# A change to a kernel

A Trainium2 kernel in Tile for eight cores. Each change is traced through the code before it is run; then its result is given, and at the end why.

## The inputs

From the reference program:

~~~python
D_MODEL = 1024
BATCH = 1
SEQ = 2048
DEPTH = 2
N_META = 16
BLOCK = 128
META_PAD = BLOCK - N_META
HEAD_DIM = 64
ROPE_THETA = 10000.0
NORM_EPS = 1e-6
NEG_INF = -1e30
SWA_HEADS = D_MODEL // (2 * HEAD_DIM)
SWA_KV_HEADS = SWA_HEADS // 4
SWA_GROUP = SWA_HEADS // SWA_KV_HEADS
SWA_WINDOW = 128
SWA_WIDTH = SWA_HEADS * HEAD_DIM
SWA_KV_WIDTH = SWA_KV_HEADS * HEAD_DIM
CONV_CHANNELS = D_MODEL // 2
CONV_WIDTH = 31
CONV_LN_EPS = 1e-5
SB_HEADS = D_MODEL // HEAD_DIM
SB_WIDTH = SB_HEADS * HEAD_DIM
AB_SPLITS = (SWA_WIDTH, SWA_KV_WIDTH, SWA_KV_WIDTH, SWA_WIDTH, 2 * CONV_CHANNELS, CONV_CHANNELS)
AB_IN = sum(AB_SPLITS)
AB_MIX = SWA_WIDTH + CONV_CHANNELS
SB_SPLITS = (SB_WIDTH, SB_WIDTH, SB_WIDTH, SB_WIDTH)
SB_IN = sum(SB_SPLITS)
N_EVEN = (DEPTH + 1) // 2
N_ODD = DEPTH // 2
kernel_name = "hybrid_swa_conformer_stickbreaking_trunk"
_drawn_inputs = setup_float32
def setup_float32(seed: int = 0) -> dict:
    key = jax.random.key(0)
    ks = jax.random.split(key, 16)
    f32 = jnp.float32
    nrm = lambda k, s: jax.random.normal(k, s, dtype=f32)
    return {
        "x": nrm(ks[0], (BATCH, SEQ, D_MODEL)),
        "meta_tokens": nrm(ks[1], (N_META, D_MODEL)),
        "ab_pre_norm": 1.0 + 0.05 * nrm(ks[2], (N_EVEN, D_MODEL)),
        "ab_w_in": nrm(ks[3], (N_EVEN, D_MODEL, AB_IN)) * D_MODEL ** -0.5,
        "ab_sinks": nrm(ks[4], (N_EVEN, SWA_HEADS)),
        "ab_conv_w": nrm(ks[5], (N_EVEN, CONV_WIDTH, CONV_CHANNELS)) * CONV_WIDTH ** -0.5,
        "ab_conv_b": 0.02 * nrm(ks[6], (N_EVEN, CONV_CHANNELS)),
        "ab_conv_ln_g": 1.0 + 0.05 * nrm(ks[7], (N_EVEN, CONV_CHANNELS)),
        "ab_conv_ln_b": 0.02 * nrm(ks[8], (N_EVEN, CONV_CHANNELS)),
        "ab_w_pw2": nrm(ks[9], (N_EVEN, CONV_CHANNELS, CONV_CHANNELS)) * CONV_CHANNELS ** -0.5,
        "ab_w_out": nrm(ks[10], (N_EVEN, AB_MIX, D_MODEL)) * AB_MIX ** -0.5,
        "ab_post_norm": 1.0 + 0.05 * nrm(ks[11], (N_EVEN, D_MODEL)),
        "sb_pre_norm": 1.0 + 0.05 * nrm(ks[12], (N_ODD, D_MODEL)),
        "sb_w_in": nrm(ks[13], (N_ODD, D_MODEL, SB_IN)) * D_MODEL ** -0.5,
        "sb_w_out": nrm(ks[14], (N_ODD, SB_WIDTH, D_MODEL)) * SB_WIDTH ** -0.5,
        "sb_post_norm": 1.0 + 0.05 * nrm(ks[15], (N_ODD, D_MODEL)),
    }
def setup_float32(seed=0):
    import zlib
    import numpy as np
    out = dict(_drawn_inputs(seed))
    spreads = {}
    factors = {'ab_sinks': 8.0, 'ab_conv_ln_b': 3.337}
    for name, (base, spread) in spreads.items():
        noise = np.random.default_rng([zlib.crc32(name.encode()), seed]).standard_normal(out[name].shape)
        drawn = base * np.exp(spread * noise) if base else spread * noise
        out[name] = __import__('jax').numpy.asarray(drawn.astype(out[name].dtype))
    for name, factor in factors.items():
        out[name] = (out[name] * factor).astype(out[name].dtype)
    return out
def setup_inputs():
    return {k: jnp.asarray(v).astype(jnp.bfloat16) for k, v in setup_float32(0).items()}
~~~

## The kernel

This version passes the check below.

~~~python
import numpy as np
import ml_dtypes
import concourse.bass as bass
import concourse.tile as tile
from concourse import mybir
from concourse.kernels.custom_comms.mesh import tile_mesh_allgather_device
from concourse.libnrt import PhysicalAddress
from concourse.replica_groups import get_dma_mask_from_physical, logical_to_physical_core_id
F32 = mybir.dt.float32
BF = mybir.dt.bfloat16
I32 = mybir.dt.int32
ACT = mybir.ActivationFunctionType
ALU = mybir.AluOpType
AX = mybir.AxisListType
GROUPS = [list(range(8))]
NEG = -1e30
def input_shard_spec():
    return {}
def _consts():
    bf = ml_dtypes.bfloat16
    half = 32
    inv = 10000.0 ** (-np.arange(half, dtype=np.float64) / half)
    rope = np.zeros((8, 128, 2, 400), np.float32)
    for r in range(8):
        pos = np.concatenate([16 + 256 * r - 128 + np.arange(384), np.arange(16)]).astype(np.float64)
        ang = inv[:, None] * pos[None, :]
        rope[r, :, 0] = np.tile(np.cos(ang), (4, 1))
        rope[r, :, 1] = np.tile(np.sin(ang), (4, 1))
    rot = np.zeros((128, 128), np.float32)
    for h in range(2):
        for i in range(32):
            rot[64 * h + i, 64 * h + 32 + i] = -1.0
            rot[64 * h + 32 + i, 64 * h + i] = 1.0
    qi = np.arange(128)[:, None]
    kj = np.arange(128)[None, :]
    m0 = np.zeros((8, 128, 2, 272), np.float32)
    m0[:, :, :, 16:144] = np.where(kj > qi, 0.0, NEG)[None, :, None]
    m0[:, :, :, 144:272] = np.where(kj <= qi, 0.0, NEG)[None, :, None]
    m0[0, :, 0, 16:144] = NEG
    mm = np.where(np.arange(16)[None, :] <= np.arange(16)[:, None], 0.0, NEG).astype(np.float32)
    pad = np.zeros((8, 128, 256), np.float32)
    for row in (0, 64):
        pad[0, row, 0:112] = -60000.0
        pad[0, row, 128:240] = -60000.0
    flag = np.zeros((8, 128, 2), np.float32)
    flag[1:, :, 0] = 1.0
    flag[0, :, 1] = 1.0
    cmask = np.zeros((128, 32), np.float32)
    cmask[np.arange(128), np.arange(128) % 32] = 0.5
    packa = np.zeros((128, 304), np.float32)
    packa[:, 0:128] = np.eye(128)
    packa[:, 128:256] = rot.T
    packa[:, 256:288] = cmask
    packa[0:16, 288:304] = mm
    packb = np.concatenate([rope.reshape(8, 128, 800), m0.reshape(8, 128, 544), flag, pad[:, :, 0:128]], axis=2)
    return dict(packa=packa.astype(bf), packb=packb.astype(bf))
def _peer(arm, rank):
    phys = logical_to_physical_core_id(arm.logical - arm.logical % 8 + rank)
    return PhysicalAddress.from_phys(phys), get_dma_mask_from_physical(arm.pa.phys, phys)
def _engines_from(arm, rank):
    phys = logical_to_physical_core_id(arm.logical - arm.logical % 8 + rank)
    return bin(get_dma_mask_from_physical(phys, arm.pa.phys)).count("1")
def kernel(tc, ins, outs):
    nc = tc.nc
    out = outs[0]
    C = _consts()
    cd = {k: nc.inline_tensor(v, name="k_" + k) for k, v in C.items()}
    pid = nc.partition_id()
    x = ins["x"]
    POOL, SP = mybir.EngineType.Pool, mybir.EngineType.SP
    gath_in = nc.dram_tensor("gath_in", [128, 2176], BF)
    gath = nc.dram_tensor("gath", [8, 128, 2176], BF)
    cwdram = nc.dram_tensor("cwdram", [4, 8, 512], BF)
    ubd = [nc.dram_tensor("ubd%d" % j, [256, 336], BF) for j in range(2)]
    og1 = nc.dram_tensor("og1", [8, 128, 1024], BF)
    import contextlib
    with contextlib.ExitStack() as st:
        cpool = st.enter_context(tc.sbuf_pool(name="const", bufs=1))
        keep = st.enter_context(tc.sbuf_pool(name="keep", bufs=1))
        psA = st.enter_context(tc.psum_pool(name="psA", bufs=2))
        psB = st.enter_context(tc.psum_pool(name="psB", bufs=1))
        psT = st.enter_context(tc.psum_pool(name="psT", bufs=1))
        xin = keep.tile([128, 3, 1024], BF, name="xin")
        xm = keep.tile([16, 1024], BF, name="xm")
        hstart = (pid * 256 + 1920) % 2048
        nc.sync.dma_start(out=xin[:, 1, :], in_=x[0, bass.ds(pid * 256, 128), :])
        nc.sync.dma_start(out=xin[:, 2, :], in_=x[0, bass.ds(pid * 256 + 128, 128), :])
        nc.sync.dma_start(out=xin[:, 0, :], in_=x[0, bass.ds(hstart, 128), :])
        packa = cpool.tile([128, 304], BF, name="packa")
        nc.scalar.dma_start(out=packa[:], in_=cd["packa"][:, :])
        ident, rotT, cmask, mm = packa[:, 0:128], packa[:, 128:256], packa[:, 256:288], packa[0:16, 288:304]
        vecs = cpool.tile([28, 128], BF, name="vecs")
        vl = [("ab_pre_norm", 8), ("ab_conv_b", 4), ("ab_conv_ln_g", 4), ("ab_conv_ln_b", 4), ("sb_pre_norm", 8)]
        vo = [0, 8, 12, 16, 20]
        nc.scalar.dma_start(out=vecs[0:8, :], in_=ins["ab_pre_norm"][0, :].rearrange("(c p) -> c p", p=128))
        nc.scalar.dma_start(out=xm[:], in_=ins["meta_tokens"][:, :])
        sink = cpool.tile([128, 8], BF, name="sink")
        nc.scalar.dma_start(out=sink[:], in_=ins["ab_sinks"][0, :].partition_broadcast(128))
        w_in_d = ins["ab_w_in"][0].rearrange("(c p) n -> p c n", p=128)
        l0 = contextlib.ExitStack()
        w0 = l0.enter_context(tc.sbuf_pool(name="w0", bufs=1))
        lw = contextlib.ExitStack()
        win = lw.enter_context(tc.sbuf_pool(name="win", bufs=1, side="right"))
        wq = win.tile([128, 8, 768], BF, name="wq")
        wglu = win.tile([128, 8, 1024], BF, name="wglu")
        wga = win.tile([128, 8, 512], BF, name="wga")
        wgb = win.tile([128, 8, 512], BF, name="wgb")
        packb = cpool.tile([128, 1474], BF, name="packb")
        nc.sync.dma_start(out=packb[:], in_=cd["packb"][bass.ds(pid, 1)].rearrange("o p a -> (o p) a"))
        rope = packb[:, 0:800].rearrange("p (a t) -> p a t", a=2)
        m0 = packb[:, 800:1344].rearrange("p (a t) -> p a t", a=2)
        pad = packb[:, 1346:1474]
        nc.sync.dma_start(out=wq[:], in_=w_in_d[:, :, 0:768])
        nc.sync.dma_start(out=wglu[:], in_=w_in_d[:, :, 1280:2304])
        cwr = cpool.tile([128, 4, 32], BF, name="cwr")
        nc.sync.dma_start(out=wga[:], in_=w_in_d[:, :, 768:1280])
        nc.sync.dma_start(out=wgb[:], in_=w_in_d[:, :, 2304:2816])
        wpw = w0.tile([128, 4, 512], BF, name="wpw")
        wo0 = w0.tile([128, 8, 1024], BF, name="wo0")
        gpost = cpool.tile([128, 2, 1024], BF, name="gpost")
        w1d = ins["sb_w_in"][0].rearrange("(c p) n -> p c n", p=128)
        mhalf = cpool.tile([128, 4], F32, name="mhalf")
        nc.gpsimd.memset(mhalf[:], -0.5)
        onesb = cpool.tile([128, 128], BF, name="onesb")
        nc.vector.memset(onesb[:], 1.0)
        onesf = cpool.tile([128, 128], F32, name="onesf")
        identf = cpool.tile([128, 128], F32, name="identf")
        flag = cpool.tile([128, 2], F32, name="flag")
        kT1 = keep.tile([128, 3, 8, 128], BF, name="kT1")
        v1 = keep.tile([128, 3, 1024], BF, name="v1")
        mt = keep.tile([128, 8, 128], BF, name="mt")
        vec = cpool.tile([128, 28], F32, name="vec")
        GAB, CB, LG, LB, GSB = 0, 8, 12, 16, 20
        def rstd_of(dst, ss, n, p=128):
            t = keep.tile([128, 4], F32, name="rs_tmp", tag="rs_tmp", bufs=4)
            nc.vector.tensor_scalar(t[:p, :n], ss, 1.0 / 1024, 1e-6, ALU.mult, ALU.add)
            nc.gpsimd.tensor_tensor(dst, t[:p, :n], mhalf[:p, :n], ALU.pow)
        a0 = l0.enter_context(tc.sbuf_pool(name="a0", bufs=1))
        hnT = a0.tile([128, 8, 400], BF, name="hnT")
        sq = a0.tile([128, 1024], BF, name="sq")
        ss0 = a0.tile([128, 4], F32, name="ss0")
        rs0 = a0.tile([128, 4], F32, name="rs0")
        nc.vector.memset(ss0[:], 1.0)
        def proj(ps, w, col, t0, t1, rhs=hnT):
            for c in range(8):
                nc.tensor.matmul(ps, w(c, col), rhs[:, c, t0:t1], start=(c == 0), stop=(c == 7))
        def w_lin(t):
            return lambda c, col: t[:, c, col:col + 128]
        qT = a0.tile([128, 4, 272], BF, name="qT")
        kT = a0.tile([128, 2, 400], BF, name="kT")
        def rope_out(dst, ps, t0, t1, n):
            qb = a0.tile([128, 400], BF, name="qb", tag="qb", bufs=2)
            nc.scalar.copy(qb[:, :n], ps)
            ps2 = psB.tile([128, 512], F32, name="ps2", tag="b")
            nc.tensor.matmul(ps2[:, :n], rotT, qb[:, :n], start=True, stop=True)
            t1_ = a0.tile([128, 400], BF, name="r1", tag="r1", bufs=2)
            t2_ = a0.tile([128, 400], BF, name="r2", tag="r2", bufs=2)
            nc.vector.tensor_tensor(t1_[:, :n], qb[:, :n], rope[:, 0, t0:t1], ALU.mult)
            nc.vector.tensor_tensor(t2_[:, :n], ps2[:, :n], rope[:, 1, t0:t1], ALU.mult)
            nc.vector.tensor_tensor(dst, t1_[:, :n], t2_[:, :n], ALU.add)
        ub = a0.tile([128, 4, 336], BF, name="ub")
        nc.vector.memset(ub[:, :, 286:316], 0.0)
        nc.vector.memset(ub[:, :, 332:336], 0.0)
        xs4 = a0.tile([128, 16, 330], BF, name="xs4")
        def f_q(i):
            ps = psA.tile([128, 512], F32, name="psq", tag="a")
            proj(ps[:, :272], w_lin(wq), 128 * i, 128, 400)
            rope_out(qT[:, i, :], ps[:, :272], 128, 400, 272)
        v0 = a0.tile([128, 4, 128], BF, name="v0")
        wkd = a0.tile([128, 8, 2, 2, 64], BF, name="wkd")
        xt = [(xin[:, 1, :], 128, 128), (xin[:, 2, :], 128, 256), (xm[:], 16, 384), (xin[:, 0, :], 128, 0)]
        ET = mybir.EngineType
        with tc.manual_schedule(engines={ET.PE, ET.DVE, ET.Pool, ET.Activation, ET.SP}):
            vps = psT.tile([128, 152], BF, name="vps", tag="t")
            nc.tensor.transpose(vps[:, 0:8], vecs[0:8, :], ident[0:8, 0:8])
            nc.vector.tensor_copy(vec[:, 0:8], vps[:, 0:8])
            for i, (t, p, c0) in enumerate(xt):
                nc.scalar.activation(sq[:p, :], t, ACT.Square, accum_out=ss0[:p, i:i + 1])
                rstd_of(rs0[:p, i:i + 1], ss0[:p, i:i + 1], 1, p)
            def x_out(i, tp):
                t, p, c0 = xt[i]
                nc.vector.tensor_tensor(hnT[:, 0:5, c0:c0 + p], tp[:, 0:5, :p], vec[:, GAB:GAB + 5].unsqueeze(2).to_broadcast([128, 5, p]), ALU.mult)
                for c in range(5, 8):
                    nc.scalar.activation(hnT[:, c, c0:c0 + p], tp[:, c, :p], ACT.Copy, scale=vec[:, GAB + c:GAB + c + 1])
            prev = None
            for i, (t, p, c0) in enumerate(xt):
                xn = a0.tile([128, 1024], BF, name="xn", tag="xn", bufs=2)
                nc.vector.tensor_scalar(xn[:p, :], t, rs0[:p, i:i + 1], None, ALU.mult)
                tp = psA.tile([128, 8, 128], BF, name="tp", tag="a")
                for c in range(8):
                    nc.tensor.transpose(tp[:, c, :p], xn[:p, 128 * c:128 * c + 128], ident[:p, :p])
                if prev:
                    x_out(i - 1, prev)
                prev = tp
            x_out(3, prev)
            nc.gpsimd.tensor_copy(wkd[:, :, :, 0, :], wq[:, :, 512:640].rearrange("p c (k d) -> p c k d", k=2))
            nc.vector.tensor_copy(wkd[:, :, :, 1, :], wq[:, :, 512:640].rearrange("p c (k d) -> p c k d", k=2))
            f_q(0)
            for k in range(2):
                ps = psA.tile([128, 512], F32, name="psk", tag="a")
                proj(ps[:, :400], lambda c, kk: wkd[:, c, kk].rearrange("p a d -> p (a d)"), k, 0, 400)
                rope_out(kT[:, k, :], ps[:, :400], 0, 400, 400)
            ps = psA.tile([128, 512], F32, name="psv", tag="a")
            for t in range(4):
                p = 128 if t < 3 else 16
                for c in range(8):
                    nc.tensor.matmul(ps[:p, 128 * t:128 * t + 128], hnT[:, c, 128 * t:128 * t + p], wq[:, c, 640:768], start=(c == 0), stop=(c == 7))
            nc.scalar.copy(v0[:, 0:3, :], ps[:, 0:384].rearrange("p (t d) -> p t d", t=3))
            nc.scalar.copy(v0[:16, 3, :], ps[:16, 384:512])
            for o, (k, n) in list(zip(vo, vl))[1:]:
                nc.scalar.dma_start(out=vecs[o:o + n, :], in_=ins[k][0, :].rearrange("(c p) -> c p", p=128))
            nc.scalar.dma_start(out=cwdram[:, 0:7, :], in_=ins["ab_conv_w"][0, 0:28].rearrange("(q s) c -> s q c", s=4))
            nc.scalar.dma_start(out=cwdram[0:3, 7, :], in_=ins["ab_conv_w"][0, 28:31])
            nc.scalar.dma_start(out=cwdram[3:4, 7, :], in_=ins["ab_conv_w"][0, 30:31])
            nc.sync.dma_start(out=wpw[:], in_=ins["ab_w_pw2"][0].rearrange("(c p) n -> p c n", p=128))
            nc.sync.dma_start(out=cwr[:], in_=cwdram[:, :, :].rearrange("s q (g c) -> (q g) s c", c=32))
            nc.sync.dma_start(out=wo0[:], in_=ins["ab_w_out"][0].rearrange("(c p) n -> p c n", p=128))
            for j, k in enumerate(("ab_post_norm", "sb_post_norm")):
                nc.sync.dma_start(out=gpost[:, j, :], in_=ins[k][0, :].partition_broadcast(128))
            nc.gpsimd.memset(onesf[:], 1.0)
            nc.gpsimd.memset(kT1[:, 0], 0.0)
            nc.gpsimd.memset(v1[:, 0], 0.0)
            nc.gpsimd.memset(mt[:], 0.0)
            nc.gpsimd.tensor_copy(identf[:], ident)
            nc.gpsimd.tensor_copy(flag[:], packb[:, 1344:1346])
        def f_vec():
            vps = psT.tile([128, 152], BF, name="vps", tag="t")
            nc.tensor.transpose(vps[:, 0:28], vecs[:], ident[0:28, 0:28])
            nc.vector.tensor_copy(vec[:, 8:28], vps[:, 8:28])
        def f_glu(i):
            psb = psA.tile([128, 512], F32, name="psgb", tag="a")
            proj(psb[:, :302], w_lin(wglu), 512 + 128 * i, 98, 400)
            tb = a0.tile([128, 302], BF, name="tb", tag="tb", bufs=2)
            nc.scalar.activation(tb[:], psb[:, :302], ACT.Tanh, scale=0.5)
            psa = psA.tile([128, 512], F32, name="psga", tag="a")
            proj(psa[:, :302], w_lin(wglu), 128 * i, 98, 400)
            nc.vector.scalar_tensor_tensor(ub[:, i, 0:286], tb[:, 0:286], 1.0, psa[:, 0:286], ALU.add, ALU.mult)
            nc.vector.scalar_tensor_tensor(ub[:, i, 316:332], tb[:, 286:302], 1.0, psa[:, 286:302], ALU.add, ALU.mult)
            if i % 2 == 1:
                j = i - 1
                nc.vector.tensor_scalar(ub[:, j:j + 2, 0:30], ub[:, j:j + 2, 0:30], flag[:, 0:1], None, ALU.mult)
                nc.vector.scalar_tensor_tensor(ub[:, j:j + 2, 14:30], ub[:, j:j + 2, 316:332], flag[:, 1:2], ub[:, j:j + 2, 14:30], ALU.mult, ALU.add)
                ud = ubd[j // 2]
                nc.sync.dma_start(out=ud[:, :].rearrange("(i p) t -> p i t", p=128), in_=ub[:, j:j + 2, :])
                for s in range(4):
                    nc.sync.dma_start(out=xs4[32 * s:32 * s + 32, 4 * j:4 * j + 8, :], in_=ud[:, s:s + 330].rearrange("(g c) t -> c g t", c=32))
        ga = a0.tile([128, 4, 272], BF, name="ga")
        gb = a0.tile([128, 4, 272], BF, name="gb")
        def f_gate(w, g, i):
            ps = psA.tile([128, 512], F32, name="psg", tag="a")
            proj(ps[:, :272], w_lin(w), 128 * i, 128, 400)
            tg = a0.tile([128, 272], BF, name="tg", tag="tg", bufs=2)
            nc.scalar.activation(tg[:], ps[:, :272], ACT.Tanh, scale=0.5)
            nc.vector.scalar_tensor_tensor(g[:, i, :], tg[:], 1.0, ps[:, :272], ALU.add, ALU.mult)
        mixT = a0.tile([128, 8, 272], BF, name="mixT")
        nsink = cpool.tile([128, 8], F32, name="nsink")
        nc.vector.tensor_scalar(nsink[:], sink[:], -1.0, None, ALU.mult)
        state = {}
        def at_a(i, qb):
            kv = i // 2
            np_ = 128 if qb < 2 else 16
            nk = 272 if qb < 2 else 16
            q0 = 128 * qb
            sc = psB.tile([128, 2, 512], F32, name="sc", tag="b2", bufs=2)
            for h in range(2):
                r = slice(64 * h, 64 * h + 64)
                nc.tensor.matmul(sc[:np_, h, 0:16], qT[r, i, q0:q0 + np_], kT[r, kv, 384:400], start=True, stop=(qb < 2), skip_group_check=True)
                if qb < 2:
                    nc.tensor.matmul(sc[:, h, 16:272], qT[r, i, q0:q0 + 128], kT[r, kv, q0:q0 + 256], start=True, stop=False, skip_group_check=True)
            for h in range(2):
                if qb < 2:
                    nc.tensor.matmul(sc[:, h, 16:272], ident, m0[:, qb, 16:272], start=False, stop=True, skip_group_check=True)
                else:
                    nc.tensor.matmul(sc[:16, h, 0:16], ident[0:16, 0:16], mm, start=False, stop=True, skip_group_check=True)
            nm = a0.tile([128, 2], F32, name="nm", tag="nm", bufs=3)
            nc.vector.tensor_reduce(nm[:np_], sc[:np_, :, 0:nk], AX.X, ALU.max, negate=True)
            m_ = a0.tile([128, 2], F32, name="m_", tag="m_", bufs=3)
            ns = nsink[:np_, 2 * i:2 * i + 2]
            nc.vector.scalar_tensor_tensor(m_[:np_], nm[:np_], 0.125, ns, ALU.mult, ALU.min)
            p_ = a0.tile([128, 2, 272], BF, name="p_", tag="p_", bufs=3)
            rsum = a0.tile([128, 4], F32, name="rsum", tag="rsum", bufs=3)
            dsk = a0.tile([128, 2], F32, name="dsk", tag="dsk", bufs=3)
            nc.vector.tensor_tensor(dsk[:np_], m_[:np_], ns, ALU.subtract)
            for h in range(2):
                nc.scalar.activation(p_[:np_, h, 0:nk], sc[:np_, h, 0:nk], ACT.Exp, bias=m_[:np_, h:h + 1], scale=0.125, accum_out=rsum[:np_, h:h + 1])
            nc.scalar.activation(rsum[:np_, 2:4], dsk[:np_], ACT.Exp)
            nc.vector.tensor_tensor(dsk[:np_], rsum[:np_, 0:2], rsum[:np_, 2:4], ALU.add)
            rd = a0.tile([128, 2], F32, name="rd", tag="rd", bufs=3)
            nc.vector.reciprocal(rd[:np_], dsk[:np_])
            for h in range(2):
                nc.vector.tensor_scalar(p_[:np_, h, 0:nk], p_[:np_, h, 0:nk], rd[:np_, h:h + 1], None, ALU.mult)
            state[i, qb] = p_
        def at_b(i, qb):
            p_ = state[i, qb]
            np_ = 128 if qb < 2 else 16
            tp = psT.tile([128, 2, 3, 128], BF, name="tpp", tag="t")
            pT = a0.tile([128, 2, 3, 128], BF, name="pT", tag="pT", bufs=2)
            for h in range(2):
                nc.tensor.transpose(tp[:16, h, 0, :np_], p_[:np_, h, 0:16], ident[:np_, :np_])
                if qb < 2:
                    nc.tensor.transpose(tp[:, h, 1, :], p_[:, h, 16:144], ident)
                    nc.tensor.transpose(tp[:, h, 2, :], p_[:, h, 144:272], ident)
            nc.scalar.copy(pT[:16, :, 0, :np_], tp[:16, :, 0, :np_])
            if qb < 2:
                nc.vector.tensor_copy(pT[:, :, 1:3, :], tp[:, :, 1:3, :])
            state[i, qb] = pT
        def at_c(i, qb):
            pT = state.pop((i, qb))
            vr = slice(64 * (i // 2), 64 * (i // 2) + 64)
            np_ = 128 if qb < 2 else 16
            q0 = 128 * qb
            o = psB.tile([128, 512], F32, name="o0", tag="b")
            for h in range(2):
                r = slice(64 * h, 64 * h + 64)
                nc.tensor.matmul(o[r, 0:np_], v0[0:16, 3, vr], pT[:16, h, 0, :np_], start=True, stop=(qb == 2))
                if qb < 2:
                    nc.tensor.matmul(o[r, 0:128], v0[:, qb, vr], pT[:, h, 1, :], start=False, stop=False)
                    nc.tensor.matmul(o[r, 0:128], v0[:, qb + 1, vr], pT[:, h, 2, :], start=False, stop=True)
            nc.vector.scalar_tensor_tensor(mixT[:, i, q0:q0 + np_], o[:, 0:np_], 0.5, ga[:, i, q0:q0 + np_], ALU.mult, ALU.mult)
        yb = a0.tile([128, 4, 272], BF, name="yb")
        cws = a0.tile([128, 8, 16], F32, name="cws")
        cwd = a0.tile([128, 16, 8, 32], BF, name="cwd")
        def f_cw():
            tpw = psT.tile([128, 128], BF, name="tpw", tag="t")
            nc.tensor.transpose(tpw[:], cwr[:].rearrange("p s c -> p (s c)"), ident)
            nc.scalar.copy(cws[:].rearrange("p q g -> p (q g)"), tpw[:])
            nc.gpsimd.memset(cws[96:128, 7, :], 0.0)
        def f_cwd(i):
            nc.gpsimd.tensor_tensor(
                cwd[:, 4 * i:4 * i + 4],
                cmask.unsqueeze(1).unsqueeze(1).to_broadcast([128, 4, 8, 32]),
                cws[:].rearrange("p q g -> p g q")[:, 4 * i:4 * i + 4].unsqueeze(3).to_broadcast([128, 4, 8, 32]), ALU.mult)
        def f_conv(i):
            ps = psA.tile([128, 512], F32, name="psc", tag="a")
            for q in range(8):
                for g in range(4):
                    nc.tensor.matmul(ps[32 * g:32 * g + 32, :302], cwd[:, 4 * i + g, q, :], xs4[:, 4 * i + g, 4 * q:4 * q + 302], start=(q == 0), stop=(q == 7), skip_group_check=True, tile_position=(0, 32 * g))
            nc.scalar.activation(yb[:, i, 0:256], ps[:, 0:256], ACT.Identity, bias=vec[:, CB + i:CB + i + 1])
            nc.scalar.activation(yb[:, i, 256:272], ps[:, 286:302], ACT.Identity, bias=vec[:, CB + i:CB + i + 1])
        mean = a0.tile([128, 272], BF, name="mean")
        xc = a0.tile([128, 4, 272], BF, name="xc")
        sqc = a0.tile([128, 4, 272], BF, name="sqc")
        c2 = a0.tile([128, 4, 272], BF, name="c2")
        def f_ln1():
            mps = psA.tile([128, 512], F32, name="mps", tag="a")
            for i in range(4):
                nc.tensor.matmul(mps[:, :272], onesb[:], yb[:, i, :], start=(i == 0), stop=(i == 3))
            nc.scalar.activation(mean[:], mps[:, :272], ACT.Copy, scale=1.0 / 512)
            nc.vector.tensor_tensor(xc[:], yb[:], mean[:].unsqueeze(1).to_broadcast([128, 4, 272]), ALU.subtract)
            nc.vector.tensor_tensor(sqc[:], xc[:], xc[:], ALU.mult)
        def f_ln2():
            vps2 = psB.tile([128, 512], F32, name="vps2", tag="b")
            for t in range(3):
                p = 128 if t < 2 else 16
                for i in range(4):
                    nc.tensor.matmul(vps2[:p, t:t + 1], sqc[:, i, 128 * t:128 * t + p], onesb[:, 0:1], start=(i == 0), stop=(i == 3))
            var = a0.tile([128, 4], F32, name="var")
            nc.gpsimd.memset(var[:], 1.0)
            nc.vector.tensor_scalar(var[:, 0:2], vps2[:, 0:2], 1.0 / 512, 1e-5, ALU.mult, ALU.add)
            nc.vector.tensor_scalar(var[:16, 2:3], vps2[:16, 2:3], 1.0 / 512, 1e-5, ALU.mult, ALU.add)
            rv = a0.tile([128, 4], F32, name="rv")
            nc.gpsimd.tensor_tensor(rv[:, 0:3], var[:, 0:3], mhalf[:, 0:3], ALU.pow)
            rb = psA.tile([128, 512], F32, name="rb", tag="a")
            for t in range(3):
                p = 128 if t < 2 else 16
                dg = a0.tile([128, 128], F32, name="dg", tag="dg", bufs=2)
                nc.vector.tensor_scalar(dg[:p, :p], identf[:p, :p], rv[:p, t:t + 1], None, ALU.mult)
                nc.tensor.matmul(rb[:, 128 * t:128 * t + p], onesf[:p, :], dg[:p, :p], start=True, stop=True)
            state["rb"] = rb
        def f_ln3():
            rb = state["rb"]
            nc.vector.tensor_tensor(xc[:], xc[:], rb[:, 0:272].unsqueeze(1).to_broadcast([128, 4, 272]), ALU.mult)
            for i in range(4):
                nc.vector.tensor_scalar(xc[:, i, :], xc[:, i, :], vec[:, LG + i:LG + i + 1], vec[:, LB + i:LB + i + 1], ALU.mult, ALU.add)
            for i in range(2):
                nc.scalar.activation(sqc[:, 2 * i:2 * i + 2], xc[:, 2 * i:2 * i + 2], ACT.Tanh, scale=0.5)
                nc.vector.scalar_tensor_tensor(c2[:, 2 * i:2 * i + 2], sqc[:, 2 * i:2 * i + 2], 1.0, xc[:, 2 * i:2 * i + 2], ALU.add, ALU.mult)
        def f_ln4():
            for j in range(4):
                ps = psA.tile([128, 512], F32, name="psp", tag="a")
                for i in range(4):
                    nc.tensor.matmul(ps[:, :272], wpw[:, i, 128 * j:128 * j + 128], c2[:, i, :], start=(i == 0), stop=(i == 3))
                nc.vector.scalar_tensor_tensor(mixT[:, 4 + j, :], ps[:, :272], 0.25, gb[:, j, :], ALU.mult, ALU.mult)
        ys = {}
        def wout0(t, cs):
            p = 128 if t < 2 else 16
            if t not in ys:
                ys[t] = psB.tile([128, 2, 512], F32, name="y", tag="b2", bufs=2)
            for n in range(2):
                for c in cs:
                    nc.tensor.matmul(ys[t][:p, n, :], mixT[:, c, 128 * t:128 * t + p], wo0[:, c, 512 * n:512 * n + 512], start=(c == 0), stop=(c == 7), skip_group_check=True)
        units = [(i, qb) for i in range(4) for qb in (0, 1, 2)]
        F = lambda f, *a: (lambda: f(*a))
        plan = {
            0: [F(f_glu, 0), F(f_q, 1)], 1: [F(f_glu, 1), F(f_gate, wga, ga, 0)], 2: [F(f_glu, 2), F(f_q, 2)], 3: [F(f_glu, 3)],
            4: [F(f_gate, wga, ga, 1), F(f_q, 3)], 5: [F(f_conv, 0)], 6: [F(f_conv, 1), F(f_gate, wga, ga, 2)], 7: [F(f_conv, 2)], 8: [F(f_conv, 3), F(f_gate, wga, ga, 3)],
            9: [F(f_ln1), F(f_gate, wgb, gb, 0)], 10: [F(f_gate, wgb, gb, 1)], 11: [F(f_ln2), F(f_gate, wgb, gb, 2)],
            12: [F(f_ln3), F(f_gate, wgb, gb, 3)],
        }
        with tc.manual_schedule(engines={mybir.EngineType.PE}):
            for n in range(len(units) + 3):
                todo = plan.get(n, [])
                if n < len(units):
                    at_a(*units[n])
                if n == 2:
                    f_vec()
                    f_cw()
                    for i in range(4):
                        f_cwd(i)
                for f in todo[0:1]:
                    f()
                if 2 <= n <= len(units) + 1:
                    at_b(*units[n - 2])
                for f in todo[1:]:
                    f()
                if n >= 3:
                    at_c(*units[n - 3])
        lw.close()
        wl1 = st.enter_context(tc.sbuf_pool(name="wl1", bufs=1, side="right", reuse_waits="tile"))
        w1 = [wl1.tile([128, 8, 1024], BF, name="w1_%d" % j) for j in range(3)]
        for j in (1, 0, 2):
            nc.sync.dma_start(out=w1[j][:], in_=w1d[:, :, 1024 * j:1024 * (j + 1)])
        wout0(1, range(4))
        f_ln4()
        wout0(0, range(4))
        h1 = keep.tile([128, 2, 1024], F32, name="h1")
        h1nT = keep.tile([128, 8, 272], BF, name="h1nT")
        st1 = keep.tile([128, 16], F32, name="st1")
        hds = {}
        def n_a(t):
            p = 128 if t < 2 else 16
            y = ys[t][:p].rearrange("p a b -> p (a b)")
            sqt = a0.tile([128, 1024], BF, name="sqt", tag="sqt", bufs=2)
            nc.scalar.activation(sqt[:p], y, ACT.Square, accum_out=st1[:p, 4 * t:4 * t + 1])
            rstd_of(st1[:p, 4 * t + 1:4 * t + 2], st1[:p, 4 * t:4 * t + 1], 1, p)
        def n_b(t):
            p = 128 if t < 2 else 16
            y = ys[t][:p].rearrange("p a b -> p (a b)")
            yg = a0.tile([128, 1024], F32, name="yg", tag="yg", bufs=2)
            nc.vector.scalar_tensor_tensor(yg[:p], y, st1[:p, 4 * t + 1:4 * t + 2], gpost[:p, 0, :], ALU.mult, ALU.mult)
            xs = xin[:, 1 + t, :] if t < 2 else xm[:]
            if t < 2:
                hd = h1[:, t, :]
            else:
                hm = a0.tile([16, 1024], F32, name="hm")
                hd = hm[:]
            nc.vector.tensor_tensor(hd, yg[:p], xs, ALU.add)
            hds[t] = hd
            sqt = a0.tile([128, 1024], BF, name="sqt", tag="sqt", bufs=2)
            nc.scalar.activation(sqt[:p], hd, ACT.Square, accum_out=st1[:p, 4 * t + 2:4 * t + 3])
            rstd_of(st1[:p, 4 * t + 3:4 * t + 4], st1[:p, 4 * t + 2:4 * t + 3], 1, p)
        def n_c(t):
            p = 128 if t < 2 else 16
            hn = a0.tile([128, 1024], BF, name="hn", tag="hn", bufs=2)
            nc.scalar.activation(hn[:p], hds[t], ACT.Copy, scale=st1[:p, 4 * t + 3:4 * t + 4])
            tp = psT.tile([128, 8, 128], BF, name="tp1", tag="t")
            for c in range(8):
                nc.tensor.transpose(tp[:, c, :p], hn[:p, 128 * c:128 * c + 128], ident[:p, :p])
            nc.vector.tensor_tensor(h1nT[:, :, 128 * t:128 * t + p], tp[:, :, :p], vec[:, GSB:GSB + 8].unsqueeze(2).to_broadcast([128, 8, p]), ALU.mult)
        wout0(1, range(4, 8))
        n_a(1)
        wout0(0, range(4, 8))
        n_a(0)
        n_b(1)
        n_b(0)
        n_c(1)
        n_c(0)
        dummy = keep.tile([1, 1], F32, name="dummy")
        nc.scalar.activation(dummy[:], h1[0:1, 0, 0:1], ACT.Sigmoid)
        wout0(2, range(8))
        n_a(2)
        n_b(2)
        n_c(2)
        nc.vector.tensor_scalar(mt[:, :, 112:128], h1nT[:, :, 256:272], flag[:, 1:2], None, ALU.mult)
        l0.close()
        wl3 = st.enter_context(tc.sbuf_pool(name="wl3", bufs=1))
        wg1 = wl3.tile([128, 8, 1024], BF, name="wg1")
        nc.sync.dma_start(out=wg1[:], in_=w1d[:, :, 3072:4096])
        wo1 = wl3.tile([128, 8, 1024], BF, name="wo1")
        nc.sync.dma_start(out=wo1[:], in_=ins["sb_w_out"][0].rearrange("(c p) n -> p c n", p=128))
        a1 = st.enter_context(tc.sbuf_pool(name="a1", bufs=1))
        qT1 = a1.tile([128, 8, 256], BF, name="qT1")
        gT1 = a1.tile([128, 8, 256], BF, name="gT1")
        one_c = a1.tile([128, 4, 257], BF, name="one_c")
        nc.gpsimd.memset(one_c[:], 0.0)
        nc.gpsimd.memset(one_c[:, :, 256:257], 1.0)
        wts = []
        for b in range(3):
            wt = a1.tile([128, 4, 257], F32, name="wt%d" % b)
            nc.gpsimd.memset(wt[:, :, 256:257], 0.0)
            wts.append(wt)
        def kown(i, t):
            ps = psA.tile([128, 512], F32, name="psk1", tag="a")
            proj(ps[:, :128], w_lin(w1[1]), 128 * i, 128 * t, 128 * t + 128, h1nT)
            nc.scalar.copy(kT1[:, 1 + t, i, :], ps[:, :128])
        def qown(i):
            ps = psA.tile([128, 512], F32, name="psq1", tag="a")
            proj(ps[:, :256], w_lin(w1[0]), 128 * i, 0, 256, h1nT)
            nc.scalar.copy(qT1[:, i, :], ps[:, :256])
        def vown(t):
            for n in range(2):
                ps = psA.tile([128, 512], F32, name="psv1", tag="a")
                for c in range(8):
                    nc.tensor.matmul(ps[:], h1nT[:, c, 128 * t:128 * t + 128], w1[2][:, c, 512 * n:512 * n + 512], start=(c == 0), stop=(c == 7))
                nc.scalar.copy(v1[:, 1 + t, 512 * n:512 * n + 512], ps[:])
        def gproj(i):
            ps = psA.tile([128, 512], F32, name="psg1", tag="a")
            proj(ps[:, :256], w_lin(wg1), 128 * i, 0, 256, h1nT)
            sg = a1.tile([128, 256], BF, name="sg", tag="sg", bufs=2)
            nc.scalar.activation(sg[:], ps[:, :256], ACT.Sigmoid)
            nc.vector.tensor_tensor(gT1[:, i, :], sg[:], ps[:, :256], ALU.mult)
        def kmeta():
            ps = psA.tile([128, 512], F32, name="pskm", tag="a")
            for i in range(8):
                proj(ps[:, 16 * i:16 * i + 16], w_lin(w1[1]), 128 * i, 112, 128, mt)
            kx = kT1[:, 0, :, 112:128]
            nc.vector.tensor_tensor(kx, kx, ps[:, 0:128].rearrange("p (i t) -> p i t", i=8), ALU.add)
        def vmeta():
            ps = psA.tile([128, 512], F32, name="psvm", tag="a")
            for i in range(8):
                proj(ps[:, 16 * i:16 * i + 16], w_lin(w1[2]), 128 * i, 112, 128, mt)
            vt = a1.tile([128, 8, 128], BF, name="vt")
            nc.gpsimd.memset(vt[:], 0.0)
            nc.scalar.copy(vt[:, :, 112:128], ps[:, 0:128].rearrange("p (i t) -> p i t", i=8))
            tp = psT.tile([128, 8, 128], BF, name="tpv", tag="t")
            for i in range(8):
                nc.tensor.transpose(tp[:, i, :], vt[:, i, :], ident)
            nc.vector.tensor_tensor(v1[:, 0], v1[:, 0], tp[:].rearrange("p i t -> p (i t)"), ALU.add)
        pl = a1.tile([128, 2, 16], F32, name="pl")
        avs = {}
        cnt = [0]
        og0 = a1.tile([128, 8, 1024], BF, name="og0")
        def sb_a(g, qb):
            z = psB.tile([128, 4, 256], F32, name="z", tag="b2", bufs=2)
            for hh in range(4):
                i, r = 2 * g + hh % 2, slice(64 * (hh // 2), 64 * (hh // 2) + 64)
                nc.tensor.matmul(z[:, hh, :], qT1[r, i, 128 * qb:128 * qb + 128], kT1[r, qb:qb + 2, i, :], start=True, stop=(qb == 1), skip_group_check=True)
                if qb == 0:
                    nc.tensor.matmul(z[:, hh, 0:128], onesb[r, :], pad[r, :], start=False, stop=True, skip_group_check=True)
            w = wts[cnt[0] % 3]
            cnt[0] += 1
            nc.scalar.activation(w[:, :, 0:256], z[:], ACT.Sigmoid, scale=-0.125)
            nc.gpsimd.affine_select(out=w[:, :, 128:256], in_=w[:, :, 128:256], pattern=[[0, 4], [-1, 128]], compare_op=ALU.is_gt, fill=1.0, base=0, channel_multiplier=1)
            P = a1.tile([128, 4, 257], F32, name="P", tag="P", bufs=2)
            flat = lambda t: t[:].rearrange("p a t -> p (a t)")[:, ::-1]
            nc.vector.tensor_tensor_scan(flat(P), flat(w), flat(one_c), 1.0, ALU.mult, ALU.add)
            a_ = a1.tile([128, 4, 256], BF, name="a_", tag="a_", bufs=3)
            nc.vector.tensor_tensor(a_[:], P[:, :, 1:257], P[:, :, 0:256], ALU.subtract)
            nc.gpsimd.tensor_copy(pl[:, qb, 4 * g:4 * g + 4], P[:, :, 0])
            avs[g, qb] = a_
        def sb_b(g, qb):
            a_ = avs[g, qb]
            tp = psT.tile([128, 4, 2, 128], BF, name="tpa", tag="t")
            for hh in range(4):
                for b in range(2):
                    nc.tensor.transpose(tp[:, hh, b, :], a_[:, hh, 128 * b:128 * b + 128], ident)
            aT = a1.tile([128, 4, 2, 128], BF, name="aT", tag="aT", bufs=5)
            nc.scalar.copy(aT[:], tp[:])
            avs[g, qb] = aT
        mix1 = a1.tile([128, 8, 256], BF, name="mix1")
        def sb_c(g, qb):
            aT = avs.pop((g, qb))
            o = psB.tile([128, 2, 128], F32, name="o1", tag="b")
            for ii in range(2):
                i = 2 * g + ii
                for hh in range(2):
                    r = slice(64 * hh, 64 * hh + 64)
                    for b in range(2):
                        nc.tensor.matmul(o[r, ii, :], v1[:, qb + b, 128 * i + 64 * hh:128 * i + 64 * hh + 64], aT[:, 2 * hh + ii, b, :], start=(b == 0), stop=(b == 1), skip_group_check=True)
            nc.vector.tensor_tensor(mix1[:, 2 * g:2 * g + 2, 128 * qb:128 * qb + 128], o[:], gT1[:, 2 * g:2 * g + 2, 128 * qb:128 * qb + 128], ALU.mult)
        with tc.collective(replica_groups=GROUPS, shared_outs=[kT1[:, 0], v1[:, 0]], sems=2, alternate_barrier_sems=True) as cc:
            def send_halo(sem, dst, src):
                for arm in tc.SwitchCoreId([POOL], n=128):
                    r = arm.logical % 8
                    if r < 7:
                        pa, mask = _peer(arm, r + 1)
                        cc.remote_dma(dst, src, remote_sem=sem, pid=pa.pnc, routing_id=pa.rid, dma_engine_mask=mask)
                    else:
                        cc.wait_entry_barrier(synchronizes=[dst])
                    if r > 0:
                        cc.wait_inc(sem, _engines_from(arm, r - 1), acquire=[dst])
            for i in range(8):
                kown(i, 1)
            send_halo(cc.sems[0], kT1[:, 0].rearrange("p i t -> p (i t)"), kT1[:, 2].rearrange("p i t -> p (i t)"))
            for i in range(8):
                qown(i)
                kown(i, 0)
                if i % 2:
                    sb_a(i // 2, 1)
            kmeta()
            sb_a(0, 0)
            vown(1)
            send_halo(cc.sems[1], v1[:, 0], v1[:, 2])
        sb_b(0, 1)
        sb_b(1, 1)
        sb_a(1, 0)
        vown(0)
        sb_b(2, 1)
        sb_b(3, 1)
        nc.sync.dma_start(out=gath_in[:, :], in_=h1nT[:].rearrange("p c t -> p (c t)"))
        tile_mesh_allgather_device(tc, gath[:, :, :], gath_in[:, :], replica_groups=GROUPS)
        def wout1(t):
            y = psB.tile([128, 2, 512], F32, name="y1", tag="b2", bufs=2)
            for n in range(2):
                for c in range(8):
                    nc.tensor.matmul(y[:, n, :], mix1[:, c, 128 * t:128 * t + 128], wo1[:, c, 512 * n:512 * n + 512], start=(c == 0), stop=(c == 7))
            sqt = a1.tile([128, 1024], BF, name="sqt1", tag="sqt1", bufs=1)
            ssf = a1.tile([128, 2], F32, name="ssf", tag="ssf", bufs=2)
            yf = y[:].rearrange("p a b -> p (a b)")
            nc.scalar.activation(sqt[:], yf, ACT.Square, accum_out=ssf[:, 0:1])
            rstd_of(ssf[:, 1:2], ssf[:, 0:1], 1)
            yg = a1.tile([128, 1024], F32, name="yg1", tag="yg1", bufs=1)
            nc.vector.scalar_tensor_tensor(yg[:], yf, ssf[:, 1:2], gpost[:, 1, :], ALU.mult, ALU.mult)
            ot = a1.tile([128, 1024], BF, name="ot", tag="ot", bufs=2)
            nc.vector.tensor_tensor(ot[:], yg[:], h1[:, t, :], ALU.add)
            return ot
        with tc.collective(replica_groups=GROUPS, shared_outs=[og0[:], og1[:, :, :]], sems=2) as cc:
            def collect(t, ot):
                land = (og0[:], og1[:, :, :].rearrange("r p d -> p r d"))[t]
                slot = (lambda r: og0[:, r, :], lambda r: og1[r])[t]
                for arm in tc.SwitchCoreId([POOL, SP], n=128):
                    r = arm.logical % 8
                    if r:
                        pa, mask = _peer(arm, 0)
                        cc.remote_dma(slot(r), ot[:], remote_sem=cc.sems[t], pid=pa.pnc, routing_id=pa.rid, dma_engine_mask=mask)
                    else:
                        cc.wait_entry_barrier(synchronizes=[land])
                        cc.wait_inc(cc.sems[t], sum(_engines_from(arm, s) for s in range(1, 8)), acquire=[land])
                        dst = out[0].rearrange("(r t p) d -> t p r d", t=2, p=128)[t]
                        nc.sync.dma_start(out=dst[:, 0, :], in_=ot[:])
                        nc.sync.dma_start(out=dst[:, 1:8, :], in_=land[:, 1:8, :])
            sb_a(2, 0)
            for i in range(4):
                gproj(i)
            vmeta()
            for g in range(2):
                sb_c(g, 1)
            sb_b(0, 0)
            sb_a(3, 0)
            for i in range(4, 8):
                gproj(i)
            for g in range(2, 4):
                sb_c(g, 1)
            sb_b(1, 0)
            ot1 = wout1(1)
            collect(1, ot1)
            for g in range(4):
                if g > 1:
                    sb_b(g, 0)
                sb_c(g, 0)
            ot0 = wout1(0)
            collect(0, ot0)
~~~

## The check

Each version is built for the chip and then run in the instruction-level simulator with its race detector on. The run must end, and the outputs must be finite and agree with the reference within bounds. A version can fail by a data race, a semaphore race, a deadlock, NaN or inf, wrong values, a read of memory that it has not written, or a refusal by the build. The simulator fills memory that was never written with NaN and refuses most reads of bytes that still belong to an earlier tile. Tile gives a tile its slot at its first write; tiles of one tag take their slots in the order in which the code first writes them, while other ready work may be reordered; a deadlock over slots is found when the kernel is built.

## Change 1, to the kernel above

~~~diff
--- before.py
+++ after.py
@@ -14,6 +14,7 @@
 AX = mybir.AxisListType
 GROUPS = [list(range(8))]
 NEG = -1e30
+LEFT = 2.0 ** -36
 def input_shard_spec():
     return {}
 def _consts():
@@ -40,8 +41,8 @@
     mm = np.where(np.arange(16)[None, :] <= np.arange(16)[:, None], 0.0, NEG).astype(np.float32)
     pad = np.zeros((8, 128, 256), np.float32)
     for row in (0, 64):
-        pad[0, row, 0:112] = -60000.0
-        pad[0, row, 128:240] = -60000.0
+        pad[0, row, 0:112] = -1e9
+        pad[0, row, 128:240] = -1e9
     flag = np.zeros((8, 128, 2), np.float32)
     flag[1:, :, 0] = 1.0
     flag[0, :, 1] = 1.0
@@ -53,7 +54,12 @@
     packa[:, 256:288] = cmask
     packa[0:16, 288:304] = mm
     packb = np.concatenate([rope.reshape(8, 128, 800), m0.reshape(8, 128, 544), flag, pad[:, :, 0:128]], axis=2)
-    return dict(packa=packa.astype(bf), packb=packb.astype(bf))
+    fbias = np.zeros((8, 8, 128, 2), np.float32)
+    for r in range(8):
+        for c in range(8):
+            for u in range(2):
+                fbias[r, c, :, u] = 0.0 if 2 * c + u <= 2 * r - 2 else 1e9
+    return dict(fbias=fbias.reshape(64, 128, 2), packa=packa.astype(bf), packb=packb.astype(bf))
 def _peer(arm, rank):
     phys = logical_to_physical_core_id(arm.logical - arm.logical % 8 + rank)
     return PhysicalAddress.from_phys(phys), get_dma_mask_from_physical(arm.pa.phys, phys)
@@ -519,7 +525,7 @@
             ps = psA.tile([128, 512], F32, name="psvm", tag="a")
             for i in range(8):
                 proj(ps[:, 16 * i:16 * i + 16], w_lin(w1[2]), 128 * i, 112, 128, mt)
-            vt = a1.tile([128, 8, 128], BF, name="vt")
+            vt = a1.tile([128, 8, 128], BF, name="vt", tag="vt")
             nc.gpsimd.memset(vt[:], 0.0)
             nc.scalar.copy(vt[:, :, 112:128], ps[:, 0:128].rearrange("p (i t) -> p i t", i=8))
             tp = psT.tile([128, 8, 128], BF, name="tpv", tag="t")
@@ -529,6 +535,85 @@
         pl = a1.tile([128, 2, 16], F32, name="pl")
         avs = {}
         cnt = [0]
+        fl = a1.tile([128, 4], F32, name="fl")
+        fli = a1.tile([1, 2], I32, name="fli")
+        def older_keys(qb):
+            nc.vector.tensor_reduce(fl[:, qb:qb + 1], pl[:, qb, :], AX.X, ALU.max)
+            if qb == 0:
+                nc.vector.tensor_tensor(fl[:, 0:1], fl[:, 0:1], flag[:, 0:1], ALU.mult)
+            nc.vector.tensor_scalar(fl[:, 2 + qb:3 + qb], fl[:, qb:qb + 1], LEFT, None, ALU.is_gt)
+            fp = psT.tile([1, 1], F32, name="fp", tag="t")
+            nc.tensor.matmul(fp[:], fl[:, 2 + qb:3 + qb], onesf[:, 0:1], start=True, stop=True)
+            nc.vector.tensor_copy(fli[:, qb:qb + 1], fp[:])
+            some = nc.values_load(fli[0:1, qb:qb + 1], min_val=0, max_val=128)
+            qs = slice(128 * qb, 128 * qb + 128)
+            def keys(K, V, nk, bias, pads=False):
+                n1 = nk + 1
+                for g in range(4):
+                    z = psB.tile([128, 4, 256], F32, name="zf", tag="b2", bufs=2)
+                    for hh in range(4):
+                        i, r = 2 * g + hh % 2, slice(64 * (hh // 2), 64 * (hh // 2) + 64)
+                        nc.tensor.matmul(z[:, hh, :nk], qT1[r, i, qs], K[r, i, :], start=True, stop=not pads, skip_group_check=True)
+                        if pads:
+                            nc.tensor.matmul(z[:, hh, :nk], onesb[r, :], pad[r, :], start=False, stop=True, skip_group_check=True)
+                    w = a1.tile([128, 4 * 257], F32, name="wf", tag="P", bufs=2)[:, 0:4 * n1]
+                    P = a1.tile([128, 4 * 257], F32, name="Pf", tag="P", bufs=2)[:, 0:4 * n1]
+                    d = a1.tile([128, 1024], F32, name="df", tag="yg1", bufs=1)[:, 0:4 * n1]
+                    w4, P4, d4 = (t.rearrange("p (a t) -> p a t", a=4) for t in (w, P, d))
+                    nc.vector.memset(w, 0.0)
+                    nc.scalar.activation(w4[:, :, 0:nk], z[:, :, 0:nk], ACT.Sigmoid, scale=-0.125, bias=bias)
+                    nc.vector.memset(d, 0.0)
+                    left = pl[:, qb, 4 * g:4 * g + 4]
+                    nc.vector.tensor_copy(d4[:, :, nk], left)
+                    nc.vector.tensor_tensor_scan(P[:, ::-1], w[:, ::-1], d[:, ::-1], 1.0, ALU.mult, ALU.add)
+                    nc.vector.tensor_copy(left, P4[:, :, 0])
+                    a_ = a1.tile([128, 4, 128], BF, name="af", tag="af", bufs=1)
+                    nc.vector.tensor_tensor(a_[:, :, 0:nk], P4[:, :, 1:n1], P4[:, :, 0:nk], ALU.subtract)
+                    tp = psT.tile([128, 4, 128], BF, name="tpf", tag="t")
+                    for hh in range(4):
+                        nc.tensor.transpose(tp[:nk, hh, :], a_[:, hh, 0:nk], ident)
+                    aT = a1.tile([128, 4, 128], BF, name="aTf", tag="aTf", bufs=1)
+                    nc.scalar.copy(aT[:nk], tp[:nk])
+                    o = psB.tile([128, 2, 128], F32, name="of", tag="b")
+                    for ii in range(2):
+                        for hh in range(2):
+                            c0 = 128 * (2 * g + ii) + 64 * hh
+                            nc.tensor.matmul(o[64 * hh:64 * hh + 64, ii, :], V[:nk, c0:c0 + 64], aT[:nk, 2 * hh + ii, :], start=True, stop=True, skip_group_check=True)
+                    t_ = a1.tile([128, 2, 128], F32, name="tf", tag="tf")
+                    nc.vector.tensor_tensor(t_[:], o[:], gT1[:, 2 * g:2 * g + 2, qs], ALU.mult)
+                    m = mix1[:, 2 * g:2 * g + 2, qs]
+                    nc.vector.tensor_tensor(m, m, t_[:], ALU.add)
+            def kv(h, nk):
+                K = a1.tile([128, 8, 128], BF, name="Kf", tag="sqt1", bufs=1)
+                V = a1.tile([128, 1024], BF, name="Vf", tag="Vf", bufs=1)
+                for i in range(8):
+                    ps = psA.tile([128, 512], F32, name="pskf", tag="a")
+                    for c in range(8):
+                        nc.tensor.matmul(ps[:, :nk], w1[1][:, c, 128 * i:128 * i + 128], h[:, c, :], start=(c == 0), stop=(c == 7))
+                    nc.scalar.copy(K[:, i, :nk], ps[:, :nk])
+                for n in range(2):
+                    ps = psA.tile([128, 512], F32, name="psvf", tag="a")
+                    for c in range(8):
+                        nc.tensor.matmul(ps[:nk, :], h[:, c, :], w1[2][:, c, 512 * n:512 * n + 512], start=(c == 0), stop=(c == 7))
+                    nc.scalar.copy(V[:nk, 512 * n:512 * n + 512], ps[:nk, :])
+                return K[:, :, :nk], V
+            with tc.If(some > 0):
+                zb = a1.tile([128, 4], F32, name="zb", tag="zb")
+                nc.vector.memset(zb[:, 0:1], 0.0)
+                nc.vector.tensor_scalar(zb[:, 1:2], flag[:, 1:2], 1e9, None, ALU.mult)
+                if qb == 1:
+                    keys(kT1[:, 0], v1[:, 0], 128, zb[:, 0:1], pads=True)
+                with tc.For_i(0, 8, 1) as j:
+                    c = 7 - j
+                    fb = a1.tile([128, 2], F32, name="fb", tag="fb")
+                    nc.sync.dma_start(out=fb[:], in_=cd["fbias"][bass.ds(pid * 8 + c, 1)].rearrange("o p u -> (o p) u"))
+                    for u in (1, 0):
+                        h = a1.tile([128, 8, 128], BF, name="hf", tag="vt")
+                        nc.sync.dma_start(out=h[:], in_=gath[bass.ds(c, 1)].rearrange("o p (c t) -> (o p) c t", c=8)[:, :, 128 * u:128 * u + 128])
+                        K, V = kv(h, 128)
+                        keys(K, V, 128, fb[:, u:u + 1])
+                K, V = kv(h1nT[:, :, 256:272], 16)
+                keys(K, V, 16, zb[:, 1:2])
         og0 = a1.tile([128, 8, 1024], BF, name="og0")
         def sb_a(g, qb):
             z = psB.tile([128, 4, 256], F32, name="z", tag="b2", bufs=2)
@@ -554,7 +639,7 @@
             for hh in range(4):
                 for b in range(2):
                     nc.tensor.transpose(tp[:, hh, b, :], a_[:, hh, 128 * b:128 * b + 128], ident)
-            aT = a1.tile([128, 4, 2, 128], BF, name="aT", tag="aT", bufs=5)
+            aT = a1.tile([128, 4, 2, 128], BF, name="aT", tag="aT", bufs=4)
             nc.scalar.copy(aT[:], tp[:])
             avs[g, qb] = aT
         mix1 = a1.tile([128, 8, 256], BF, name="mix1")
@@ -642,11 +727,13 @@
             for g in range(2, 4):
                 sb_c(g, 1)
             sb_b(1, 0)
+            older_keys(1)
             ot1 = wout1(1)
             collect(1, ot1)
             for g in range(4):
                 if g > 1:
                     sb_b(g, 0)
                 sb_c(g, 0)
+            older_keys(0)
             ot0 = wout1(0)
             collect(0, ot0)
~~~

### Trace

1. The hunks in order.
- `LEFT` is a new constant.
- `pad` goes from -60000 to -1e9 on rows 0 and 64.
- New inline tensor `fbias`, float32 [64,128,2].
- `vt` gets the explicit tag "vt".
- New tiles `fl` and `fli`, and `older_keys`. It uses PSUM tags "t", "b2", "b", "a" and SBUF tags "P", "yg1", "sqt1", "vt", "Vf", "af", "aTf", "tf", "zb", "fb". It reads `gath`, `kT1`, `v1`, `h1nT`, `w1`, `pl`, `onesf`, and writes `pl` and `mix1`.
- `aT` goes from 5 bufs to 4.
- Two calls of `older_keys` are added, before `wout1(1)` and `wout1(0)`.

2. Pad value. Does -1e9 produce NaN? In `sb_a(g,0)` on core 0, `onesb[r,:]` against `pad[r,:]` contracts 64 rows of which one is nonzero, so z is about -1e9 in fp32. `scale=-0.125` gives 1.25e8, finite, and sigmoid saturates to 1, as it did at 7500. No product of zero and infinity arises. Meta columns 112..127 keep pad 0.

3. The `aT` ring with 4 slots. Writers run (0,1),(1,1),(2,1),(3,1), filling all four. The fifth is `sb_b(0,0)`, which reuses the slot of (0,1). `sb_c` for g=0 and g=1 at qb=1 is written before `sb_b(0,0)`, so that slot's last reader does not depend on the fifth write. `sb_b(1,0)` takes the slot of (1,1), also read already. Then (2,0) and (3,0) take the slots of (2,1) and (3,1), read by `for g in range(2, 4): sb_c(g, 1)`. No cycle.

4. Space, per partition, padded to 32 bytes.
- const: 608+256+32+2976+256+4096+32+256+512+512+32+128+32 = 9728.
- keep: xin, kT1, v1 18432; xm and mt 4096; rs_tmp 128; h1 8192; h1nT 4352; st1 and dummy 96: 35296.
- wl1 49152, wl3 32768.
- a1 without new names: qT1 and gT1 8192, one_c 2080, wts 12384, sg 1024, vt 2048, pl 128, og0 16384, P 8256, a_ 6144, aT 8192, mix1 4096, sqt1 2048, ssf 64, yg1 4096, ot 4096 = 79232.
- new: fl 32, fli 32, af 1024, aTf 1024, Vf 2048, tf 1024, zb 32, fb 32 = 5248, making a1 84480.

The total is 9728+35296+49152+32768+84480 = 211424. The Trainium skill's SBUF page leaves about 208 KiB, 212992 bytes, on trn2. The margin is about 1,400 bytes. Shared tags do not grow: `wf` and `Pf` are 4112 bytes like `P`, `df` 4096 like `yg1`, `Kf` 2048 like `sqt1`, `hf` 2048 like `vt`. It fits.

5. PSUM: psA 2 banks, "b" 1, "b2" 2x2, "t" 1, total 8. `fp` [1,1] takes the "t" bank, `zf` 4096 bytes takes one "b2" slot, `of` 1024 bytes takes "b". Nothing is added.

6. The test value, executed on every core. `pl[:, qb, :]` is written by `nc.gpsimd.tensor_copy(pl[:, qb, 4 * g:4 * g + 4], ...)` for g 0..3. For qb=1 these lie in the first collective; for qb=0 `sb_a(3,0)` precedes both calls. So all 16 columns exist. `fl[:, qb]` is written before `fl[:, 2+qb]`, which is written before the matmul. The matmul has lhsT [128,1] and rhs `onesf[:,0:1]`, fp32, giving [1,1] in PSUM, the count of rows. VectorE reads PSUM and converts to int32 in `fli`. The count is 0..128, matching `max_val=128`. Operands are legal and none is unwritten.

7. Is the branch taken? Each window has at least 128 earlier keys, except core 0 at qb=0. There `flag[:,0:1]` is 0 and zeroes the test. Factors are sigmoids of modest scores, about one half each, so products after 128 keys lie far below 2^-36. The passing version drops the remainder altogether and agrees with the reference, which fits. The branch is probably untaken in the check, though it must still build and should be correct.

8. Algebra if taken. The window of qb=0 is tiles 2r-1 and 2r, of qb=1 tiles 2r and 2r+1. `2 * c + u <= 2 * r - 2` admits 0..2r-2, and `if qb == 1` adds tile 2r-1 from `kT1[:, 0]` first. For r=3, c=7: 14 and 15 exceed 4, bias 1e9, w=1, no weight. At c=2, u=1 gives 5, masked, and u=0 gives 4, admitted. At c=0 both are admitted. Order is newest to oldest, then the 16 meta keys. On core 0 slot 0 already holds meta, and `zb[:, 1:2]` masks the last call. No key is double counted.

9. The scan. In the reversed view, segment a=3 begins at index nk with w=0 and d=left, so P=left, then multiplies down to index 0. `left` is then rewritten from `P4[:, :, 0]`. For nk=16, n1=17 and the flat width is 68, and both memsets cover it. Differences index 1..n1 against 0..nk. Consistent.

10. PSUM groups in `keys`. hh 0,1 use rows 0-63 in bank 0; hh 2,3 use rows 64-127 in bank 1. Could two row tiles meet in one bank? Each head is 1024 bytes, so no. With `pads=True` the second matmul follows its own start at once, before the next start clears the bank's bits, so the sum survives. In `of`, the 64-partition halves are separate quadrants and every matmul is start and stop.

11. Slots inside the branch. `wf` and `Pf` occupy the two "P" slots; the next g waits for the scan and the subtract, both earlier. `Kf` and `Vf` are read by four g, then replaced by the next `kv`. `hf` is released after `kv`. Across the first call, `aT` (0,0),(1,0) and `a_` (2,0),(3,0) stay live, but no branch tile uses those tags. No wait cycle.

12. Indexing. `pid * 8 + c` lies in 0..63 against 64 rows, and c in 0..7 against `gath`'s 8. `gath` rows are 2176 = 8x272, the layout `gath_in` copies from `h1nT`, so 128u..128u+127 selects tile u. The gather was issued before with no reader; the new reads are dependences on the DRAM tensor for Tile to order. The helper's body is not printed.

13. Control flow within the collective. `collect` already switches on the core inside it. A core taking the branch only arrives late. The loop's back edge resets semaphores; whether those of `cc` are exempt does not show in the printed lines. With the branch untaken, no back edge runs. `mix1` is read by `wout1` afterwards in program order.

14. Weighing. No fault follows from the printed lines. The riskiest new access is the read of `gath` and the `If`/`For_i` built inside the collective; the reads are ordered by Tile's dependences, and the test value keeps them unexecuted. The next risk is space, closed by 211424 against about 212,800. Should it fail, a build refusal is likeliest. The forecast is a pass.

Verdict before the run: it passes the check (chance of passing: 75 in 100).

### Result

The version passed the check.

## Why change 1 passed

A near version deadlocked:

~~~text
concourse.bass_interp.DeadlockException: Deadlock detected!
Tile af_2764 (needed by I-2742, BassTileConditionalBlock from kernel.py::600) is waiting for a slot of tag 'a_' of pool 'a1' (bufs=3); only 2 of that tag's slots are held (by a__2466, a__2641), but this control-flow block can't start until as many are free as its body uses.
If the tiles on a line above must be live at the same time, raise bufs= for their tag or give some of them another tag.
Core 0, ins I-3583, InstMatmult from kernel.py::691 deadlocked waiting for instruction I-3488, InstTensorTensor from kernel.py::585 to complete in instruction I-3583
[cut]
~~~

From that version to this one:

~~~diff
--- before.py
+++ after.py
@@ -568,10 +568,10 @@
                     nc.vector.tensor_tensor_scan(P[:, ::-1], w[:, ::-1], d[:, ::-1], 1.0, ALU.mult, ALU.add)
                     nc.vector.tensor_copy(left, P4[:, :, 0])
-                    a_ = a1.tile([128, 4, 256], BF, name="af", tag="a_", bufs=3)
+                    a_ = a1.tile([128, 4, 128], BF, name="af", tag="af", bufs=1)
                     nc.vector.tensor_tensor(a_[:, :, 0:nk], P4[:, :, 1:n1], P4[:, :, 0:nk], ALU.subtract)
                     tp = psT.tile([128, 4, 128], BF, name="tpf", tag="t")
                     for hh in range(4):
                         nc.tensor.transpose(tp[:nk, hh, :], a_[:, hh, 0:nk], ident)
-                    aT = a1.tile([128, 4, 128], BF, name="aTf", tag="sg", bufs=2)
+                    aT = a1.tile([128, 4, 128], BF, name="aTf", tag="aTf", bufs=1)
                     nc.scalar.copy(aT[:nk], tp[:nk])
                     o = psB.tile([128, 2, 128], F32, name="of", tag="b")
@@ -640,5 +640,5 @@
                 for b in range(2):
                     nc.tensor.transpose(tp[:, hh, b, :], a_[:, hh, 128 * b:128 * b + 128], ident)
-            aT = a1.tile([128, 4, 2, 128], BF, name="aT", tag="aT", bufs=5)
+            aT = a1.tile([128, 4, 2, 128], BF, name="aT", tag="aT", bufs=4)
             nc.scalar.copy(aT[:], tp[:])
             avs[g, qb] = aT
~~~

The easiest place to break was the slots at `older_keys(1)`. `sb_a(2, 0)` and `sb_a(3, 0)` have already run, while `sb_b(2, 0)` and `sb_b(3, 0)` stand after the call, so two `a_` tiles stay live across the `tc.If`. The rule comes from the message: a control-flow block "can't start until as many are free as its body uses". In the near version the body drew `af` from tag `a_`. Two of three slots were held, likely by those two tiles, and one free slot did not suffice. Their releasing transposes use the single tag `t` slot, which the body's `tpf` must take first, so likely neither side could move.

Here `tag="af", bufs=1` keeps the body off `a_`, and `aTf` likewise leaves `sg`. The two new tags cost 2048 bytes, and `aT` with `bufs=4` gives 2048 back. The total is 211424 of about 212,800 bytes. With five `aT` slots it would be 213472, too much. Four suffice because each reused slot's `sb_c` is written before the `sb_b` that reuses it. The other shared SBUF tags, `P`, `yg1`, `sqt1` and `vt`, have no live holder with a later reader at either call.

On a chip. No chip run of this version is shown, and a pass in the simulator leaves that open.

The trace in hindsight. The forecast was right. Step 11 decided it: the live `a_` tiles of (2,0) and (3,0) cross the block, "but no branch tile uses those tags". It did not name the stricter rule that a block's slots must be free before it starts. Step 3 closed the four `aT` slots, and step 4's bytes recount to 211424 with about 1,400 to spare.



Step 7 rested on a guess about score sizes ("Factors are sigmoids of modest scores"). Steps 12 and 13 rested on unprinted helper and library code. The pass settles that the block builds inside the collective. It does not show which way the branch went, so the values from the fallback and the loop's semaphore resets may not have been run.

To carry over. When a conditional block borrows pool tags from the surrounding code, list the tiles live across its entry whose last reader is written after it, and check that the remaining slots of each tag cover all that the body uses. When a separate tag is the way out, add up the bytes again.
